# Token-first ordering of the FFN tail and of the last attention output product, with the next stage's token-0 transposes issued earlier

A Trainium2 kernel in raw Bass, reviewed for correctness before it was run.

## The reference

~~~python
import jax, jax.numpy as jnp
from jax import lax
import numpy as np
import math
D_MODEL = 1024
BATCH = 1
SEQ = 256
DEPTH = 1
CHUNK = 64
MEM_LEN = 256
FOX_HEADS = 8
FOX_HEAD_DIM = 64
FOX_WIDTH = FOX_HEADS * FOX_HEAD_DIM
POOL_WIDTH = D_MODEL - FOX_WIDTH
POOL_WINDOWS = (2, 4, 8, 16)
POOL_GROUPS = len(POOL_WINDOWS)
POOL_GROUP_DIM = POOL_WIDTH // POOL_GROUPS
IN_COLS = 3 * FOX_WIDTH + POOL_WIDTH + FOX_HEADS
MEM_HEADS = 4
MEM_HEAD_DIM = 128
MEM_WIDTH = MEM_HEADS * MEM_HEAD_DIM
D_FF = ((-(-8 * D_MODEL // 3) + 255) // 256) * 256
Q_BLOCK = 128
EPS = 1e-6
def rmsnorm(x, g):
    xf = x.astype(jnp.float32)
    y = xf * lax.rsqrt(jnp.mean(xf * xf, axis=-1, keepdims=True) + EPS)
    return (y * g.astype(jnp.float32)).astype(x.dtype)
def forgetting_attention(q, k, v, f_logit):
    c = jnp.cumsum(jax.nn.log_sigmoid(f_logit.astype(jnp.float32)), axis=-1)
    scale = FOX_HEAD_DIM ** -0.5
    S = q.shape[2]
    outs = []
    for start in range(0, S, Q_BLOCK):
        end = start + Q_BLOCK
        qb = q[:, :, start:end]
        kb = k[:, :, :end]
        vb = v[:, :, :end]
        s = jnp.einsum('bhqd,bhkd->bhqk', qb, kb, preferred_element_type=jnp.float32) * scale
        s = s + c[:, :, start:end, None] - c[:, :, None, :end]
        qpos = start + jnp.arange(Q_BLOCK)
        kpos = jnp.arange(end)
        s = jnp.where(kpos[None, :] <= qpos[:, None], s, -jnp.inf)
        p = jax.nn.softmax(s, axis=-1)
        outs.append(jnp.einsum('bhqk,bhkd->bhqd', p.astype(vb.dtype), vb))
    return jnp.concatenate(outs, axis=2)
def multiscale_pool(p, w_pool, pool_scale):
    B, S, _ = p.shape
    pf = p.astype(jnp.float32).reshape(B, S, POOL_GROUPS, POOL_GROUP_DIM)
    cs = jnp.concatenate([jnp.zeros((B, 1, POOL_GROUPS, POOL_GROUP_DIM), jnp.float32),
                          jnp.cumsum(pf, axis=1)], axis=1)
    t = jnp.arange(S)
    outs = []
    for g, w in enumerate(POOL_WINDOWS):
        csg = cs[:, :, g]
        lower = jnp.pad(csg, ((0, 0), (w - 1, 0), (0, 0)))[:, :S]
        cnt = jnp.minimum(t + 1, w).astype(jnp.float32)[None, :, None]
        mixed = (csg[:, 1:] - lower) / cnt - pf[:, :, g]
        outs.append(jnp.einsum('bsc,cd->bsd', mixed, w_pool[g].astype(jnp.float32)))
    y = jnp.concatenate(outs, axis=-1) * pool_scale.astype(jnp.float32)
    return y.astype(p.dtype)
def head_split(t, n_heads, head_dim):
    B, S, _ = t.shape
    return t.reshape(B, S, n_heads, head_dim)
def first_inputs(seed: int = 0) -> dict:
    key = jax.random.key(seed)
    ks = jax.random.split(key, 24)
    f32 = jnp.float32
    D = D_MODEL
    def nrm(k, shape, fan_in):
        return jax.random.normal(k, shape, f32) * (fan_in ** -0.5)
    def gain(k, shape):
        return 1.0 + 0.05 * jax.random.normal(k, shape, f32)
    return {
        "x": jax.random.normal(ks[0], (BATCH, SEQ, D), f32),
        "mem": jax.random.normal(ks[1], (BATCH, MEM_LEN, D), f32),
        "g_mix": gain(ks[2], (DEPTH, D)),
        "w_in": nrm(ks[3], (DEPTH, D, IN_COLS), D),
        "b_forget": 3.0 + 0.5 * jax.random.normal(ks[4], (DEPTH, FOX_HEADS), f32),
        "g_q_fox": gain(ks[5], (DEPTH, FOX_HEAD_DIM)),
        "g_k_fox": gain(ks[6], (DEPTH, FOX_HEAD_DIM)),
        "w_pool": nrm(ks[7], (DEPTH, POOL_GROUPS, POOL_GROUP_DIM, POOL_GROUP_DIM), POOL_GROUP_DIM),
        "pool_scale": gain(ks[8], (DEPTH, POOL_WIDTH)),
        "w_out": nrm(ks[9], (DEPTH, D, D), D),
        "g_mem_q": gain(ks[10], (DEPTH, D)),
        "g_mem_kv": gain(ks[11], (DEPTH, D)),
        "w_mem_q": nrm(ks[12], (DEPTH, D, MEM_WIDTH), D),
        "w_mem_kv": nrm(ks[13], (DEPTH, D, 2 * MEM_WIDTH), D),
        "g_q_mem": gain(ks[14], (DEPTH, MEM_HEAD_DIM)),
        "g_k_mem": gain(ks[15], (DEPTH, MEM_HEAD_DIM)),
        "w_mem_out": nrm(ks[16], (DEPTH, MEM_WIDTH, D), MEM_WIDTH),
        "g_ffn": gain(ks[17], (DEPTH, D)),
        "w_gate_up": nrm(ks[18], (DEPTH, D, 2 * D_FF), D),
        "w_down": nrm(ks[19], (DEPTH, D_FF, D), D_FF),
    }
def first_block(x, mem, g_mix, w_in, b_forget, g_q_fox, g_k_fox, w_pool, pool_scale, w_out,
              g_mem_q, g_mem_kv, w_mem_q, w_mem_kv, g_q_mem, g_k_mem, w_mem_out,
              g_ffn, w_gate_up, w_down):
    B, S, _ = x.shape
    h = x
    for l in range(DEPTH):
        xn = rmsnorm(h, g_mix[l])
        z = jnp.einsum('bsd,dc->bsc', xn, w_in[l])
        q = z[..., :FOX_WIDTH]
        k = z[..., FOX_WIDTH:2 * FOX_WIDTH]
        v = z[..., 2 * FOX_WIDTH:3 * FOX_WIDTH]
        p_in = z[..., 3 * FOX_WIDTH:3 * FOX_WIDTH + POOL_WIDTH]
        f_logit = z[..., 3 * FOX_WIDTH + POOL_WIDTH:] + b_forget[l]
        q = rmsnorm(head_split(q, FOX_HEADS, FOX_HEAD_DIM), g_q_fox[l]).transpose(0, 2, 1, 3)
        k = rmsnorm(head_split(k, FOX_HEADS, FOX_HEAD_DIM), g_k_fox[l]).transpose(0, 2, 1, 3)
        v = head_split(v, FOX_HEADS, FOX_HEAD_DIM).transpose(0, 2, 1, 3)
        fox = forgetting_attention(q, k, v, f_logit.transpose(0, 2, 1))
        fox = fox.transpose(0, 2, 1, 3).reshape(B, S, FOX_WIDTH)
        pool = multiscale_pool(p_in, w_pool[l], pool_scale[l])
        h = h + jnp.einsum('bsc,cd->bsd', jnp.concatenate([fox, pool], axis=-1), w_out[l])
        hn = rmsnorm(h, g_mem_q[l])
        mn = rmsnorm(mem, g_mem_kv[l])
        mq = rmsnorm(head_split(jnp.einsum('bsd,dc->bsc', hn, w_mem_q[l]), MEM_HEADS, MEM_HEAD_DIM), g_q_mem[l])
        mkv = jnp.einsum('bmd,dc->bmc', mn, w_mem_kv[l])
        mk = rmsnorm(head_split(mkv[..., :MEM_WIDTH], MEM_HEADS, MEM_HEAD_DIM), g_k_mem[l])
        mv = head_split(mkv[..., MEM_WIDTH:], MEM_HEADS, MEM_HEAD_DIM)
        sc = jnp.einsum('bshd,bmhd->bhsm', mq, mk, preferred_element_type=jnp.float32) * (MEM_HEAD_DIM ** -0.5)
        pm = jax.nn.softmax(sc, axis=-1).astype(mv.dtype)
        mo = jnp.einsum('bhsm,bmhd->bshd', pm, mv).reshape(B, S, MEM_WIDTH)
        h = h + jnp.einsum('bsc,cd->bsd', mo, w_mem_out[l])
        hn = rmsnorm(h, g_ffn[l])
        gu = jnp.einsum('bsd,df->bsf', hn, w_gate_up[l])
        act = jax.nn.silu(gu[..., :D_FF]) * gu[..., D_FF:]
        h = h + jnp.einsum('bsf,fd->bsd', act, w_down[l])
    return h
DEPTH_2 = 2
N_A_LAYERS = DEPTH_2 // 2
N_B_LAYERS = DEPTH_2 - N_A_LAYERS
HEAD_DIM = 64
N_HEADS = D_MODEL // (2 * HEAD_DIM)
D_FF_2 = 2816
CONV_WIDTH = 3
NORM_EPS = 1e-6
def rmsnorm_2(x, g):
    xf = x.astype(jnp.float32)
    y = xf * lax.rsqrt(jnp.mean(xf * xf, axis=-1, keepdims=True) + NORM_EPS)
    return (y * g.astype(jnp.float32)).astype(x.dtype)
def swiglu(x, w_gu, w_down):
    gate, up = jnp.split(x @ w_gu, 2, axis=-1)
    return (jax.nn.silu(gate) * up) @ w_down
def short_gated_conv(xn, w_in, conv_k, w_out):
    b_gate, c_gate, z = jnp.split(xn @ w_in, 3, axis=-1)
    u = c_gate * z
    rhs = conv_k[:, None, :].astype(u.dtype)
    conv = lax.conv_general_dilated(
        u, rhs, window_strides=(1,), padding=[(CONV_WIDTH - 1, 0)],
        dimension_numbers=('NWC', 'WIO', 'NWC'), feature_group_count=u.shape[-1])
    return (b_gate * conv) @ w_out
def alibi_slopes(n_heads):
    return 2.0 ** (-8.0 * jnp.arange(1, n_heads + 1, dtype=jnp.float32) / n_heads)
def shared_kv(h, kv_norm_g, w_kv):
    Bsz, S, _ = h.shape
    k_flat, v_flat = jnp.split(rmsnorm_2(h, kv_norm_g) @ w_kv, 2, axis=-1)
    k = k_flat.reshape(Bsz, S, N_HEADS, 2, HEAD_DIM)
    v = v_flat.reshape(Bsz, S, N_HEADS, 2 * HEAD_DIM)
    return k, v
def diff_attention(xn, k, v, w_q, lam_params, subln_g, w_o, lambda_init):
    Bsz, S, _ = xn.shape
    q = (xn @ w_q).reshape(Bsz, S, N_HEADS, 2, HEAD_DIM)
    lp = lam_params.astype(jnp.float32)
    lam = jnp.exp(jnp.sum(lp[0] * lp[1])) - jnp.exp(jnp.sum(lp[2] * lp[3])) + lambda_init
    scale = HEAD_DIM ** -0.5
    n_blocks = S // Q_BLOCK
    q_blocks = q.reshape(Bsz, n_blocks, Q_BLOCK, N_HEADS, 2, HEAD_DIM).swapaxes(0, 1)
    slopes = alibi_slopes(N_HEADS)
    kpos = jnp.arange(S)
    def one_block(args):
        q_blk, start = args
        qpos = start + jnp.arange(Q_BLOCK)
        dist = (qpos[:, None] - kpos[None, :]).astype(jnp.float32)
        s = jnp.einsum('bqhcd,bkhcd->bhcqk', q_blk, k,
                       preferred_element_type=jnp.float32) * scale
        s = s - slopes[None, :, None, None, None] * dist
        s = jnp.where(dist >= 0, s, -jnp.inf)
        p = jax.nn.softmax(s, axis=-1)
        a = p[:, :, 0] - lam * p[:, :, 1]
        return jnp.einsum('bhqk,bkhe->bqhe', a, v)
    o = lax.map(one_block, (q_blocks, jnp.arange(n_blocks) * Q_BLOCK))
    o = o.swapaxes(0, 1).reshape(Bsz, S, N_HEADS, 2 * HEAD_DIM).astype(jnp.float32)
    o = o * lax.rsqrt(jnp.mean(o * o, axis=-1, keepdims=True) + NORM_EPS)
    o = o * subln_g.astype(jnp.float32) * (1.0 - lambda_init)
    return o.reshape(Bsz, S, N_HEADS * 2 * HEAD_DIM).astype(xn.dtype) @ w_o
def second_inputs(seed: int = 0) -> dict:
    key = jax.random.key(seed)
    ks = jax.random.split(key, 16)
    D = D_MODEL
    nrm = lambda k, shape, fan_in: jax.random.normal(k, shape, jnp.float32) * fan_in ** -0.5
    x = jax.random.normal(ks[0], (BATCH, SEQ, D), jnp.float32)
    ffn_w_gu = nrm(ks[1], (DEPTH_2, 2, D, 2 * D_FF_2), D)
    ffn_w_down = nrm(ks[2], (DEPTH_2, 2, D_FF_2, D), D_FF_2)
    norm_g = 1.0 + 0.05 * jax.random.normal(ks[3], (DEPTH_2, 6, D), jnp.float32)
    conv_w_in = nrm(ks[4], (N_A_LAYERS, D, 3 * D), D)
    conv_k = nrm(ks[5], (N_A_LAYERS, CONV_WIDTH, D), CONV_WIDTH)
    conv_w_out = nrm(ks[6], (N_A_LAYERS, D, D), D)
    kv_norm_g = 1.0 + 0.05 * jax.random.normal(ks[7], (D,), jnp.float32)
    w_kv = nrm(ks[8], (D, 2 * D), D)
    attn_w_q = nrm(ks[9], (N_B_LAYERS, D, D), D)
    attn_lambda = 0.1 * jax.random.normal(ks[10], (N_B_LAYERS, 4, HEAD_DIM), jnp.float32)
    attn_subln_g = 1.0 + 0.05 * jax.random.normal(ks[11], (N_B_LAYERS, 2 * HEAD_DIM), jnp.float32)
    attn_w_o = nrm(ks[12], (N_B_LAYERS, D, D), D)
    return {"x": x, "ffn_w_gu": ffn_w_gu, "ffn_w_down": ffn_w_down, "norm_g": norm_g,
            "conv_w_in": conv_w_in, "conv_k": conv_k, "conv_w_out": conv_w_out,
            "kv_norm_g": kv_norm_g, "w_kv": w_kv, "attn_w_q": attn_w_q,
            "attn_lambda": attn_lambda, "attn_subln_g": attn_subln_g, "attn_w_o": attn_w_o}
def second_block(x, ffn_w_gu, ffn_w_down, norm_g, conv_w_in, conv_k, conv_w_out,
              kv_norm_g, w_kv, attn_w_q, attn_lambda, attn_subln_g, attn_w_o):
    h = x
    k = v = None
    for l in range(DEPTH_2):
        g = norm_g[l]
        if l == N_A_LAYERS:
            k, v = shared_kv(h, kv_norm_g, w_kv)
        h = h + 0.5 * rmsnorm_2(swiglu(rmsnorm_2(h, g[0]), ffn_w_gu[l, 0], ffn_w_down[l, 0]), g[1])
        xn = rmsnorm_2(h, g[2])
        if l < N_A_LAYERS:
            mix = short_gated_conv(xn, conv_w_in[l], conv_k[l], conv_w_out[l])
        else:
            j = l - N_A_LAYERS
            lambda_init = 0.8 - 0.6 * math.exp(-0.3 * l)
            mix = diff_attention(xn, k, v, attn_w_q[j], attn_lambda[j],
                                 attn_subln_g[j], attn_w_o[j], lambda_init)
        h = h + rmsnorm_2(mix, g[3])
        h = h + 0.5 * rmsnorm_2(swiglu(rmsnorm_2(h, g[4]), ffn_w_gu[l, 1], ffn_w_down[l, 1]), g[5])
    return h
def setup_inputs(seed=0):
    out = dict(first_inputs(seed))
    for name, value in second_inputs(seed + 1).items():
        if name != "x":
            out[name + "_2"] = value
    return out
def reference(
    x, mem, g_mix, w_in, b_forget, g_q_fox, g_k_fox, w_pool, pool_scale, w_out, g_mem_q,
    g_mem_kv, w_mem_q, w_mem_kv, g_q_mem, g_k_mem, w_mem_out, g_ffn, w_gate_up, w_down,
    ffn_w_gu_2, ffn_w_down_2, norm_g_2, conv_w_in_2, conv_k_2, conv_w_out_2, kv_norm_g_2,
    w_kv_2, attn_w_q_2, attn_lambda_2, attn_subln_g_2, attn_w_o_2,
):
    x = first_block(
        x, mem, g_mix, w_in, b_forget, g_q_fox, g_k_fox, w_pool, pool_scale, w_out, g_mem_q,
        g_mem_kv, w_mem_q, w_mem_kv, g_q_mem, g_k_mem, w_mem_out, g_ffn, w_gate_up, w_down,
    )
    return second_block(
        x, ffn_w_gu_2, ffn_w_down_2, norm_g_2, conv_w_in_2, conv_k_2, conv_w_out_2, kv_norm_g_2,
        w_kv_2, attn_w_q_2, attn_lambda_2, attn_subln_g_2, attn_w_o_2,
    )
_drawn_inputs = setup_inputs
def setup_inputs(seed=0):
    import zlib
    import numpy as np
    out = dict(_drawn_inputs(seed))
    spreads = {}
    factors = {'g_q_fox': 3.135,
     'g_k_fox': 3.151,
     'g_mem_q': 6.713,
     'g_mem_kv': 4.337,
     'g_q_mem': 6.553,
     'g_k_mem': 6.325,
     'g_ffn': 5.26,
     'kv_norm_g_2': 28.392,
     'attn_subln_g_2': 39.512,
     'norm_g_2': 6.601,
     'attn_lambda_2': 8.0}
    for name, (base, spread) in spreads.items():
        noise = np.random.default_rng([zlib.crc32(name.encode()), seed]).standard_normal(out[name].shape)
        drawn = base * np.exp(spread * noise) if base else spread * noise
        out[name] = __import__('jax').numpy.asarray(drawn.astype(out[name].dtype))
    for name, factor in factors.items():
        out[name] = (out[name] * factor).astype(out[name].dtype)
    return out
~~~

## The kernel before

This version passed the check below.

Parts that the change does not touch are left out, as marked.

~~~python
import math
from contextlib import ExitStack
import numpy as np
import concourse.bass as bass
from concourse import mybir
F32 = mybir.dt.float32
F32R = mybir.dt.float32r
ALU = mybir.AluOpType
ACT = mybir.ActivationFunctionType
AX = mybir.AxisListType
P = 128
S = 256
TOKS = S // P
D = 1024
KD = D // P
HALF = 512
FOX_H, FOX_DH = 8, 64
MEM_H, MEM_DH = 4, 128
DIFF_H, DIFF_DH = 8, 64
FF = 2816
FJ = FF // 256
WINDOWS = (2, 4, 8, 16)
EPS = 1e-6
NEG = -1.0e37
RING = 3
UNIT = 2048
U_IN, U_MK, U_OUT, U_MV0, U_MQ, U_MV1, U_MO = 0, 8, 10, 14, 15, 17, 18
U_FFN = (20, 65, 126, 171, 232)
U_CIN, U_COUT = 110, 122
U_K, U_Q0, U_V0, U_Q1, U_V1, U_O = 216, 220, 222, 224, 226, 228
UNITS = 277
SQUARES = 4
GROUPS = SQUARES + 3
FFN_OPS = [("N0a", 0), ("N0b", 0), ("N1a", 0), ("N1b", 0)]
# ... lines 35 to 39 left out
OP = {name: i for i, name in enumerate(FFN_OPS)}
FFN_UNITS = len(FFN_OPS)
SUMS = ((1, "T1"), (1, "T2"), (2, "T1"), (2, "T2"), (3, "T1"), (3, "T2"), (3, "T4"))
# ... lines 43 to 55 left out
LOADED = [u for u in range(UNITS) if not is_product(u)]
LOAD = {u: i for i, u in enumerate(LOADED)}
APART = (U_CIN + 1,) + tuple(u + 1 for u in U_FFN)
def home(u):
    return RING if u in APART else u % RING
XT_ORDER = [("x", 8), ("mq", 8), ("ffn0", 8), ("ffn1", 8), ("cin", 8),
            ("cout", 8), ("ffn2", 8), ("ffn3", 8), ("ffn4", 8)]
XT = {}
TD = {}
# ... lines 65 to 72 left out
CHUNKS = dict(XT_ORDER)
ST = {n: i for i, n in enumerate(["h0", "mem", "h1", "h2", "h3", "y0", "h4", "y1", "h5", "y2", "h6", "y3",
                                  "h7", "y4", "h8", "y5"])}
MEAN = {n: 4.0 if n in ("y0", "y2", "y3", "y5") else 1.0 for n in ST}
TOK1 = {n: i + 1 for i, n in enumerate(["ffn1", "cin", "ffn3", "q", "out"])}
H_UP = {n: i for i, n in enumerate(["mq", "ffn0", "ffn1", "cin", "ffn2", "ffn3", "q", "ffn4", "out"])}
# ... lines 79 to 83 left out
G_MIX, G_MEMKV, G_MEMQ, G_FFN, G_KV, G_POOL, G_SUB, G_QF, G_KF, G_QM, G_KM = (
    120, 128, 136, 144, 152, 160, 164, 165, 166, 167, 168)
G_ROWS2 = 49
G_ONE = 169
def n2(layer, i):
    return G_N2 + (layer * 6 + i) * KD
def build(nc, a, out):
    lambda_init = 0.8 - 0.6 * math.exp(-0.3)
    SUB_M = 1.0 / (1.0 - lambda_init) ** 2
    slopes = [2.0 ** (-8.0 * (h + 1) / DIFF_H) for h in range(DIFF_H)]
    ctx = ExitStack()
    with ctx:
        def sb(name, shape, dt=F32):
            return ctx.enter_context(nc.sbuf_tensor(name, shape, dt))
        def sem(name):
            return ctx.enter_context(nc.semaphore(name))
# ... lines 100 to 106 left out
        Z = sb("Z", [P, TOKS, 4 * HALF])
        QT = sb("QT", [P, 8, S])
        KT = sb("KT", [P, 8, S])
        VD = sb("VD", [P, TOKS, D])
# ... lines 111 to 132 left out
        CK = 64 + FOX_H
        SQ = tmp[:, :, :].rearrange("p t c -> p (t c)")
# ... lines 135 to 144 left out
        SS = sb("row_squares", [P, len(ST), TOKS, 2])
        SV = sb("row_var", [P, len(ST), TOKS])
        RS = sb("row_rstd", [P, len(ST), TOKS])
        HS = sb("head_squares", [P, 5, 16])
        HV = sb("head_var", [P, 5, 16])
        HR = sb("head_rstd", [P, 5, 16])
# ... lines 151 to 167 left out
        WB = {"B11": Z[:, 0, :], "B12": Z[:, 1, :], "B21": QT[:, :, :].rearrange("p c t -> p (c t)"),
              "B22": nat[:, :, :].rearrange("p t c -> p (t c)")}
        WT = {"T1": KT[:, :, :].rearrange("p c t -> p (c t)"), "T2": VD[:, :, :].rearrange("p t c -> p (t c)"),
              "T3": WB["B12"]}
        WT["T4"] = WT["T2"]
        OPERAND = {"P1": "B11", "P2": "B21", "P3": "B22", "P4": "T4", "P5": "T1", "P6": "T2", "P7": "T3"}
# ... lines 174 to 178 left out
        PAD = 8
# ... lines 180 to 191 left out
        B = [ctx.enter_context(nc.psum_tensor(f"B{i}", [P, HALF], F32)) for i in range(6)]
        T = [ctx.enter_context(nc.psum_tensor(f"T{i}", [P, HALF], F32)) for i in range(2)]
        PAIR = [(B[0], B[1]), (B[2], B[3]), (B[4], B[5])]
        TURN = [T[0], T[1], B[4], B[5]]
        TURN_LATE = [T[0], T[1], B[2], B[3]]
        TURN_MEM = [T[1], B[5], B[4], B[2]]
        def turn_banks(name):
            return {"ffn0": TURN_MEM, "ffn4": TURN_LATE}.get(name, TURN)
        GU = PAIR[2]
        ROUND = [(T[1], B[4], B[5]), (B[5], T[1], B[4]), (B[4], B[5], T[1])]
# ... lines 202 to 205 left out
        FILL = PAIR[1]
        OUTP = (PAIR[0], PAIR[1])
        MQB, MVB = PAIR[0], PAIR[1]
        MO0, MO1 = (B[2], B[3]), (B[0], B[1])
        MOP = ((MO0[0], MO1[0]), (MO0[1], MO1[1]))
        F0 = (B[3], B[0])
        AO = (PAIR[0], PAIR[2])
# ... lines 213 to 279 left out
        M_S, M_X, M_E, M_R = FOX_H, 2 * FOX_H, 2 * FOX_H, FOX_H
        D_S, D_X, D_E, D_R = M_S + MEM_H, M_X + MEM_H, M_E + 2 * MEM_H, M_R + MEM_H
        HT_QF, HT_KF, HT_KM, HT_QM, HT_KD, HT_QD = 0, 1, 2, 3, 4, 6
        FEED_U, FEED_B = (1, 2, 5, 6), (3, 4, 7, 8)
        EV_IN, EV_MEMKV, EV_CIN, EV_K, EV_Q0, EV_V0, EV_Q1, EV_V1 = 0, 4, 6, 12, 14, 15, 16, 17
        EV_P = EV_IN + 3
        SLOTS = ((2, 3), (3, 2), (1, 1), (2, 1), (1, 1), (2, 1), (1, 1), (1, 3))
        HN_D = 5
        FILL_Q, FILL_V = ((3, 3), (3, 4)), ((2, 3), (3, 3), (2, 1), (2, 0))
        @block.sync
        def _(sp):
# ... lines 291 to 300 left out
            def block_in(name, p, w_gu):
# ... lines 302 to 304 left out
                for i in (0, 2):
                    sp.dma_start(r[:, i:i + 2, :], gu[:, k0 + i:k0 + i + 2, col:col + HALF]).then_inc(b_in[name], 16)
            def ffn(f, w_gu, w_dn, first_blocks=None, next_gu=None):
                u0 = U_FFN[f]
                gu = w_gu.rearrange("(k p) f -> p k f", p=P)
                def up(name):
# ... lines 311 to 314 left out
                    load(u, [(r[:, :, 0:256], gu[:, k0:k0 + 4, j * 256:j * 256 + 256]),
                             (r[:, :, 256:512], gu[:, k0:k0 + 4, j * 256 + FF:j * 256 + FF + 256])])
                def down(name, p=0):
                    u, d = u0 + OP[name, p], down_block(name, p)
                    rows = w_dn[d * 256:d * 256 + 256, :].rearrange("(k p) f -> p k f", p=P)
# ... lines 320 to 593 left out
        def _(act):
# ... lines 595 to 625 left out
            def h_squares(stat, reader, t):
                waits = [(in_x[t], 16)] * 2 if reader == "x" else [(h_up, h_ready(reader, t, half)) for half in range(2)]
                tok_squares(stat, lambda t, half: h[:, t, half * HALF:half * HALF + HALF], t, waits)
            def sum_squares(stat, reader, u_last, late_split=None, gain=0, pairs=PAIR, early=4):
                tok_squares(stat, lambda t, half: pairs[half][t][:, :], 0,
                            [sum_done(reader, u_last, 0, half) for half in range(2)])
# ... lines 632 to 634 left out
                tok_squares(stat, lambda t, half: pairs[half][t][:, :], 1,
                            [sum_done(reader, u_last, 1, half) for half in range(2)])
            def turned(name, gain_cols, u0, squares=lambda t: None, k0=0):
                turned_hi(name, gain_cols, 0, k0)
                squares(0)
# ... lines 640 to 646 left out
            def head_square(n, src, e):
# ... lines 648 to 651 left out
                act.activation(SQ[:, :].rearrange("p (t c) -> p t c", t=2), src, ACT.Square).then_inc(hn_sq, 1)
            def heads_out(n, dst, gain_col=None, scale=1.0, bank=T[0]):
                act.wait_ge(ht, 2 * n + 1)
                g = scale if gain_col is None else gains[:, gain_col:gain_col + 1]
# ... lines 656 to 670 left out
            def fox_queries_out():
# ... lines 672 to 677 left out
                ins.then_inc(ht_a, 1)
            def probs_out(r0, i, cols, bank=None):
                act.wait_ge(at_r, r0 + i + 1)
                if i >= 2:
# ... lines 682 to 839 left out
            def copy_t1(f):
                act.wait_ge(t1_in, 32 * f + 64)
                act.activation(WT["T2"], WT["T1"], ACT.Copy).then_inc(t2_copy, 1)
            def ffn(f, stat, reader, gain, k0=0, kv=False):
                u0 = U_FFN[f]
                if f:
# ... lines 846 to 980 left out
            def conv_hi(p):
                act.wait_ge(conv_x, p + 1)
                act.wait_ge(w_used, U_CIN + 11 if p < 2 else U_CIN + 12)
                act.activation(xhi[:, 2 * p:2 * p + 2, :], convx[:, 2 * p:2 * p + 2, :], ACT.Copy).then_inc(xt_hi, 2)
            split_at(U_CIN + 3)
# ... lines 986 to 1110 left out
        def _(dve):
# ... lines 1112 to 1135 left out
            def turned_lo(name, gain_cols, t, k0=0, k1=KD):
                for k in range(k0, min(k1, CHUNKS[name])):
# ... lines 1138 to 1141 left out
                    dve.scalar_tensor_tensor(out=xlo[:, k, x], in0=turn_banks(name)[k // 2][:, (k % 2) * P:(k % 2) * P + P],
                                             scalar=gains[:, g:g + 1], in1=xhi[:, k, x].bitcast(F32),
                                             op0=ALU.mult, op1=ALU.subtract).then_inc(xt_lo, 1)
            def turned(name, gain_cols, u0, update=lambda t: None, late_split=None, between=lambda: None):
                update(0)
                if late_split == "before":
# ... lines 1148 to 1156 left out
            def evac(e, u_last, dst, pair, stat):
                dve.wait_ge(w_used, u_last + 1)
                dve.wait_ge(rstd, 2 * ST[stat] + 2)
                dve.tensor_scalar(dst, pair[1][:, :], RS[:, ST[stat], 1:2], None, ALU.mult).then_inc(ev_d, 1)
            def head_sum(n, heads, dh):
                dve.wait_ge(hn_sq, n + 1)
                dve.tensor_reduce(HS[:, n, 0:TOKS * heads], SQ[:, :].rearrange("p (h d) -> p h d", d=dh), AX.X, ALU.add)\
                    .then_inc(hn_sum, 1)
            def head_scale(n, x, heads, dh):
                dve.wait_ge(hn_r, n + 1)
                v = x.rearrange("p t (h d) -> p t h d", d=dh)
                for t in range(TOKS):
                    r = HR[:, n, t * heads:(t + 1) * heads].unsqueeze(2).to_broadcast([P, heads, dh])
                    dve.tensor_tensor(v[:, t], v[:, t], r, ALU.mult).then_inc(hn_x, 1)
            def heads_out(n, dst, gain_col=None, scale=1.0, bank=T[1]):
                dve.wait_ge(ht, 2 * n + 2)
                g = scale if gain_col is None else gains[:, gain_col:gain_col + 1]
# ... lines 1174 to 1212 left out
            def fill_evac(unit, dst, stat):
                dve.wait_ge(w_used, unit + 1)
                dve.wait_ge(rstd, 2 * ST[stat] + 2)
                dve.tensor_scalar(dst, FILL[1][:, :], RS[:, ST[stat], 1:2], None, ALU.mult).then_inc(ev_d, 1)
            def widest_window():
                src = poolT[3]
# ... lines 1219 to 1257 left out
            for g, dh in ((G_QF, FOX_DH), (G_QM, MEM_DH)):
                dve.tensor_scalar(gains[:, g:g + 1], gains[:, g:g + 1], dh ** -0.5, None, ALU.mult).then_inc(gain_ok, 1)
            dve.wait_ge(gain_ok, 6)
            dve.wait_ge(wf_hi_s, 1)
# ... lines 1262 to 1375 left out
            def mem_max(t, g):
                dve.wait_ge(at_s, M_S + 2 * t + g + 1)
                col = MEM_H * t + 2 * g
                dve.tensor_reduce(nmax[:, col:col + 2], B[4 + g][:, :].rearrange("p (h c) -> p h c", h=2), AX.X, ALU.max,
                                  negate=True).then_inc(at_x, 1)
            def mem_sums(t):
                c = slice(MEM_H * t, MEM_H * t + MEM_H)
# ... lines 1383 to 1410 left out
            dve.wait_ge(rstd, 2 * ST["mem"] + 2)
            dve.tensor_scalar(memV[:, 1, :], MVB[1][:, :], RS[:, ST["mem"], 1:2], None, ALU.mult).then_inc(ev_d, 1)
            dve.wait_ge(ht, 2 * HT_QM + 2)
            dve.tensor_scalar(QT[:, 0:4, P:2 * P], T[0][:, :].rearrange("p (c t) -> p c t", c=4), gains[:, G_QM:G_QM + 1],
                              None, ALU.mult).then_inc(ht_d, 1)
            mem_out(0)
            mem_max(1, 0)
# ... lines 1418 to 1429 left out
            split_at(22)
            def kv_round_lo(r):
                t, k0 = r // 2, 4 * (r % 2)
                dve.wait_ge(kv_hi, r + 1)
# ... lines 1434 to 1454 left out
            def ffn(f, stat, reader, gain, update=lambda t: None, kv=False):
# ... lines 1456 to 1532 left out
                for p in range(1, SQUARES):
# ... lines 1534 to 1538 left out
                    block("P6", p)
                    if p not in ADDED_T4:
                        weight_sum("T4", f, p)
                    block("P3", p)
                    block("P7", p)
                    act_out(2 * p)
                    weights("Da", p - 1)
                    act_out(2 * p + 1)
                    block("P2", p)
                    result("C22", p)
                    block("P4", p)
                    result("C12", p)
                    if p + 1 < SQUARES:
                        weight_sum("T1", f, p + 1)
                    weights("Db", p - 1)
                    result("C11", p)
                weights("N2a")
                square_act(SQUARES - 1, 0)
                weights("N2b")
                square_act(SQUARES - 1, 1)
                next_sum("T1")
                weights("Da", SQUARES - 1)
                next_sum("T2")
                act_out(2 * SQUARES)
                act_out(2 * SQUARES + 1)
                weights("Db", SQUARES - 1)
                act_of(GROUPS - 1, GU)
                if kv:
                    kv_round_lo(0)
                weights("DN2")
                act_out(FJ - 1)
                if kv:
                    kv_round_lo(1)
                split_at(u0 + FFN_UNITS)
                if kv:
                    kv_round_lo(2)
                    kv_round_lo(3)
                split_at(u0 + FFN_UNITS + 1)
            ffn(0, "h2", "ffn0", G_FFN)
            ffn(1, "h3", "ffn1", n2(0, 0), lambda t: h_update("ffn1", U_FFN[0] + FFN_UNITS - 1, t))
            turned("cin", lambda k: n2(0, 2) + k, U_CIN, lambda t: post_update(0, "y0", "cin", t))
            def conv_evac(g):
                evac(EV_CIN + g, U_CIN + 2 * g + 1, conv_places[g][:, 1, :], PAIR[g % 3], "h4")
            def conv_taps(p):
                dve.wait_ge(conv_u, p + 1)
                for w in (1, 0):
                    for k in (2 * p, 2 * p + 1):
                        if w == 0 and k == 2 * p:
                            dve.wait_ge(dve_step, steps[0])
                        g = gains[:, G_CONV + 8 * w + k:G_CONV + 8 * w + k + 1]
                        ins = dve.scalar_tensor_tensor(out=convx[:, k, :], in0=uT[:, k % 4, w:w + S], scalar=g,
                                                       in1=convx[:, k, :], op0=ALU.mult, op1=ALU.add)
                    if w:
                        steps[0] += 1
                        ins.then_inc(dve_step, 1)
                ins.then_inc(conv_c, 1)
            def conv_gate(p):
                dve.wait_ge(conv_t, FEED_B[p])
                dve.wait_ge(conv_c, p + 1)
                x = convx[:, 2 * p:2 * p + 2, :]
                dve.tensor_tensor(x, T[p % 2][:, :].rearrange("p (k t) -> p k t", k=2), x, ALU.mult).then_inc(conv_x, 1)
            def conv_lo(p):
                k = slice(2 * p, 2 * p + 2)
                dve.wait_ge(xt_hi, XT["cout"] + 2 * p + 2)
                dve.tensor_tensor(xlo[:, k, :], convx[:, k, :], xhi[:, k, :].bitcast(F32), ALU.subtract)\
                    .then_inc(xt_lo, 2)
            split_at(U_CIN + 3)
            conv_evac(0)
            for g in (1, 2, 3):
                split_at(U_CIN + 2 * g + 2, U_CIN + 2 * g + 3)
                if g == 1:
                    dve.memset(uT[:, :, 0:2], 0.0).then_inc(pads_ok, 1)
                if g == 3:
                    conv_taps(0)
                conv_evac(g)
            split_at(U_CIN + 10)
            conv_taps(1)
            conv_gate(0)
            split_at(U_CIN + 11)
            conv_gate(1)
            conv_evac(4)
# ... lines 1620 to 1629 left out
            split_at(*range(U_COUT + 2, U_COUT + 6))
            ffn(2, "h5", "ffn2", n2(0, 4), lambda t: post_update(1, "y1", "ffn2", t))
            ffn(3, "h6", "ffn3", n2(1, 0), lambda t: post_update(2, "y2", "ffn3", t), kv=True)
            def q_round_lo(j):
                dve.wait_ge(q_hi, j + 1)
# ... lines 1635 to 1640 left out
            def queries_out(g, bank):
                dve.wait_ge(ht, 2 * (HT_QD + g) + 2)
                for c in (2, 3):
                    ins = dve.tensor_scalar(QT[:, 4 * g + c, :], bank[:, (c - 2) * S:(c - 1) * S],
                                            DIFF_DH ** -0.5 / slopes[4 * g + c], None, ALU.mult)
                ins.then_inc(ht_d, 1)
            post_update(3, "y3", "q", 0)
# ... lines 1648 to 1748 left out
            split_at(U_O + 4, U_O + 5)
            ffn(4, "h8", "ffn4", n2(1, 4), lambda t: post_update(4, "y4", "ffn4", t, AO))
            for t in range(TOKS):
                post_update(5, "y5", "out", t)
        @block.tensor
        def _(pe):
            def turn(name, t, j, src, waits):
                for w in waits(t, j // 2):
                    pe.wait_ge(*w)
# ... lines 1758 to 1775 left out
            def group(u, banks):
                k_unit(u, banks, 0)
                k_unit(u + 1, banks, 4)
            def first_group(u, name, banks, src, waits, halves=False, tok0=None, turned=False, turn_at=(5, 7)):
                for j in range(0 if turned else 2 if halves else 4):
                    turn(name, 0, j, src, waits)
                if u == U_IN:
                    keep_warm(8)
                for t in range(TOKS):
                    for k in range(KD):
# ... lines 1786 to 1795 left out
                        if halves and t == 0 and k == 3:
                            turn(name, 0, 2, src, waits)
                            turn(name, 0, 3, src, waits)
                        if t == 0 and k in turn_at:
                            turn(name, 1, 2 * turn_at.index(k), src, waits)
                            turn(name, 1, 2 * turn_at.index(k) + 1, src, waits)
            def last_group(u, banks, nxt):
                for t in range(TOKS):
                    for k in range(KD):
                        if t and k == KD - 1:
                            for j in range(4):
                                turn(nxt, 0, j, h, h_waits(nxt))
                        if t == 0 and k % 4 == 0:
                            pe.wait_ge(w_lo, u + k // 4 - 1)
# ... lines 1810 to 1812 left out
                        if t == 0 and k in (0, KD - 1):
                            ins.then_inc(tok0_done, 1)
            def h_waits(reader):
                return lambda t, half: [(h_up, h_ready(reader, t, half))]
            def evacuated(e):
# ... lines 1818 to 1838 left out
            def fill(n0, n1):
                for n in range(n0, n1):
# ... lines 1841 to 1857 left out
                    elif m == 11:
                        ins.then_inc(fill_tok0, 1)
            def causal_turn(i, src, done, bank=None):
                for b in range(3):
                    ins = pe.transpose((T[i % 2] if bank is None else bank)[:, b * P:b * P + P], src[:, b * P:b * P + P],
                                       ident[:, :])
                ins.then_inc(done, 1)
            def causal_values(i, out0, out1, v):
                pe.matmul(out0, pT[i % 2][:, 0:P], v[:, 0, :], start=True, stop=True)
                pe.matmul(out1, pT[i % 2][:, P:2 * P], v[:, 0, :], start=True, stop=False)
                pe.matmul(out1, pT[i % 2][:, 2 * P:3 * P], v[:, 1, :], start=False, stop=True).then_inc(at_v, 1)
            def fox_scores(i):
                c, q = i // 2, qz_g[0][:, i % 2, i // 2, :]
# ... lines 1871 to 2000 left out
            pe.wait_ge(mix_lo, 1)
            out_part(U_OUT + 2, OUTP[0], 0, 0).then_inc(tok0_done, 1)
            pe.wait_ge(hn_x, 6)
            heads_turn(HT_KM, nat[:, :, HALF:D], PAIR[2])
            pe.wait_ge(w_lo, U_OUT + 2)
            out_part(U_OUT + 3, OUTP[1], 0, 0).then_inc(tok0_done, 1)
            pe.wait_ge(mix_lo, 2)
            out_part(U_OUT + 2, OUTP[0], 1, 0).then_inc(w_used, 1)
            t_free_heads(HT_KM)
            for j in range(4):
                turn("mq", 0, j, h, h_waits("mq"))
            out_part(U_OUT + 3, OUTP[1], 1, 0).then_inc(w_used, 1)
            def mem_values_product(t, u, k0):
# ... lines 2014 to 2059 left out
            def mem_out(t, half):
# ... lines 2061 to 2063 left out
                for k in range(4):
                    ins = product(MOP[half][t], (U_MO + half) % RING, columns(k), k, t, k == 0, k == 3)
                ins.then_inc(w_used if t else tok0_done, 1)
            def ffn0_first(t, k):
                u = U_FFN[0]
# ... lines 2069 to 2076 left out
            for k in range(KD):
                queries(0, k)
                if k in (4, 5):
                    turn("mq", 1, 2 * k - 8, h, h_waits("mq"))
                    turn("mq", 1, 2 * k - 7, h, h_waits("mq"))
            mem_values_product(1, U_MV0, 0).then_inc(w_used, 1)
            for k in range(KD):
# ... lines 2084 to 2106 left out
            mem_values(1)
            turn("ffn0", 0, 0, h, h_waits("ffn0"))
            turn("ffn0", 0, 1, h, h_waits("ffn0"))
            turn("ffn0", 0, 2, h, h_waits("ffn0"))
            turn("ffn0", 0, 3, h, h_waits("ffn0"))
            mem_out_turn(1)
            ffn0_first(0, 0)
# ... lines 2114 to 2116 left out
            for k in range(2, KD):
                if k >= 6:
                    turn("ffn0", 1, 2 * (k - 6), h, h_waits("ffn0"))
                    turn("ffn0", 1, 2 * (k - 6) + 1, h, h_waits("ffn0"))
                ffn0_first(0, k)
            for k in range(KD):
                ffn0_first(1, k)
            def kv_round(r):
                t, k0 = r // 2, 4 * (r % 2)
                if r:
# ... lines 2127 to 2130 left out
            def ffn(f, reader, waits, kv=False, turned=False, nxt=None):
                u0 = U_FFN[f]
                if f:
                    first_group(u0, reader, PAIR[0], h, waits, turned=turned)
                def up_unit(name):
                    u, k0 = u0 + OP[name, 0], 4 * (name[-1] == "b")
# ... lines 2137 to 2141 left out
                def block(name, p):
                    u = u0 + OP[name, p]
                    xb, yb, zb = square_banks(p)
                    bank, k0, t, sums = {
                        "P1": (xb, 0, 0, False), "P5": (zb, 4, 1, True), "P6": (xb, 0, 0, True), "P3": (zb, 4, 0, True),
                        "P7": (xb, 0, 1, True), "P2": (yb, 4, 0, False), "P4": (xb, 4, 1, False)}[name]
                    first = name in ("P1", "P5", "P2")
                    hi, lo = (yhi, ylo) if sums else (xhi, xlo)
# ... lines 2150 to 2153 left out
                    ins.then_inc(w_used, 1)
                def down_part(d, u, t, half):
                    hi, lo = act_parts(d)
                    slot = home(u)
# ... lines 2158 to 2164 left out
                    return ins
                def down_ready(name, p):
                    u, d = u0 + OP[name, p], down_block(name, p)
                    pe.wait_ge(w_lo, u - 1)
                    pe.wait_ge(act_lo, FJ * f + d + 1)
                    return d, u
                def down(name, p=0, between=lambda: None):
                    d, u = down_ready(name, p)
                    for t in range(TOKS):
                        if t:
                            between()
                        for half in range(2):
                            ins = down_part(d, u, t, half)
                    ins.then_inc(w_used, 1)
                def turn_act(d, g, c0=0):
# ... lines 2180 to 2194 left out
                for p in range(SQUARES):
# ... lines 2196 to 2201 left out
                    pe.wait_ge(snap, m + 1)
                    block("P6", p)
                    if p:
                        turn_act(2 * p, 1 + p)
                        turn_act(2 * p + 1, 1 + p, 256)
                    pe.wait_ge(snap, m + 2)
                    block("P3", p)
                    pe.wait_ge(snap, m + 3)
                    block("P7", p)
                    if p:
                        down("Da", p - 1)
                        pe.wait_ge(act_lo, FJ * f + 2 * p + 2)
                        block("P2", p)
                    else:
                        down("D0")
                    pe.wait_ge(c_ok, m + 1)
                    block("P4", p)
                    if p:
                        down("Db", p - 1)
                    else:
                        down("D1")
                pe.wait_ge(c_ok, 3 * SQUARES * (f + 1))
                up_unit("N2a")
                turn_act(2 * SQUARES, 1 + SQUARES)
                turn_act(2 * SQUARES + 1, 1 + SQUARES, 256)
                up_unit("N2b")
                if kv:
                    pe.wait_ge(act_lo, FJ * f + 2 * SQUARES + 2)
                    kv_round(0)
                down("Da", SQUARES - 1)
                turn_act(FJ - 1, GROUPS - 1)
                if kv:
                    kv_round(1)
                down("Db", SQUARES - 1, (lambda: kv_round(2)) if kv else (lambda: None))
                if kv:
                    kv_round(3)
                d, u = down_ready("DN2", 0)
                down_part(d, u, 0, 0).then_inc(tok0_done, 1)
                down_part(d, u, 0, 1).then_inc(tok0_done, 1)
                down_part(d, u, 1, 0).then_inc(tok1_half, 1)
                if nxt:
                    for j in range(4):
                        turn(nxt, 0, j, h, h_waits(nxt))
                down_part(d, u, 1, 1).then_inc(w_used, 1)
            ffn(0, "ffn0", h_waits("ffn0"), nxt="ffn1")
            ffn(1, "ffn1", h_waits("ffn1"), turned=True)
            first_group(U_CIN, "cin", PAIR[0], h, h_waits("cin"))
            def conv_feed(p, is_b):
                if not is_b:
                    pe.wait_ge(conv_p, p // 2 + 1)
                    src = Z[:, :, 512:1024] if p < 2 else Z[:, :, 1536:2048]
                    if p >= 2:
                        pe.wait_ge(conv_x, p - 1)
                else:
                    evacuated(EV_CIN + (0 if p < 2 else 5))
                    src = Z[:, :, 0:512] if p < 2 else nat[:, :, 512:1024]
                    pe.wait_ge(conv_u, p + 1)
                for k in range(2):
                    c = (2 * p + k) % 4 * P
                    for t in range(TOKS):
                        ins = pe.transpose(T[p % 2][:, (2 * k + t) * P:(2 * k + t) * P + P], src[:, t, c:c + P],
                                           ident[:, :])
                ins.then_inc(conv_t, 1)
            group(U_CIN + 2, PAIR[1])
            group(U_CIN + 4, PAIR[2])
            evacuated(EV_CIN)
            k_unit(U_CIN + 6, PAIR[0], 0)
            conv_feed(0, False)
            k_unit(U_CIN + 7, PAIR[0], 4)
            conv_feed(1, False)
            conv_feed(0, True)
            evacuated(EV_CIN + 1)
            k_unit(U_CIN + 8, PAIR[1], 0)
            conv_feed(1, True)
            k_unit(U_CIN + 9, PAIR[1], 4)
            evacuated(EV_CIN + 2)
            k_unit(U_CIN + 10, PAIR[2], 0)
            conv_feed(2, False)
            conv_feed(3, False)
            k_unit(U_CIN + 11, PAIR[2], 4)
            evacuated(EV_CIN + 3)
            for k in range(KD):
                if k % 4 == 0:
                    pe.wait_ge(w_lo, U_COUT + k // 4 - 1)
                if k % 2 == 0:
                    pe.wait_ge(xt_lo, XT["cout"] + k + 2)
                for t in range(TOKS):
                    ins = product(PAIR[0][t], (U_COUT + k // 4) % RING, columns(k), k, t, k == 0, k == KD - 1)
                if k % 4 == 3:
                    ins.then_inc(w_used, 1)
                if k < 2:
                    conv_feed(k + 2, True)
            last_group(U_COUT + 2, PAIR[1], "ffn2")
            ffn(2, "ffn2", h_waits("ffn2"), turned=True)
            ffn(3, "ffn3", h_waits("ffn3"), kv=True)
            def q_round(j):
                if j >= 2:
                    pe.wait_ge(q_lo, j - 1)
                for k in (2 * j, 2 * j + 1):
                    for t in range(TOKS):
                        ins = pe.transpose(T[j % 2][:, (2 * (k % 2) + t) * P:(2 * (k % 2) + t) * P + P],
                                           h[:, t, k * P:k * P + P], ident[:, :])
                ins.then_inc(q_t, 1)
            def triples(u, banks, n0, n1, hi, lo):
                for n in range(n0, n1):
                    m = n % 8
                    k, t = n // 8 * 4 + m // 2, m % 2
                    if m == 0:
                        pe.wait_ge(w_lo, u + n // 8 - 1)
                    ins = product(banks[t], (u + n // 8) % RING, columns(k), k, t, k == 0, k == KD - 1, hi, lo)
                    if m == 7:
                        ins.then_inc(w_used, 1)
            def out_heads(half, k, t):
                u = U_O + half + (0 if k < 4 else 2)
                ins = product(AO[half][t], u % RING, columns(k), k, t, k == 0, k == KD - 1)
                if k == KD - 1 or k == 3 and t:
                    ins.then_inc(w_used if t else tok0_done, 1)
            def heads_pair(p):
                pe.wait_ge(at_o, 4 + p + 1)
                if p:
                    pe.wait_ge(ao_lo, p)
                for c in range(2):
                    for t in range(TOKS):
                        ins = pe.transpose(T[1][:, (2 * c + t) * P:(2 * c + t) * P + P],
                                           nat[:, t, (2 * p + c) * P:(2 * p + c) * P + P], ident[:, :])
                ins.then_inc(ao_t, 1)
            def diff_scores(c):
                if c >= DIFF_H:
# ... lines 2330 to 2334 left out
                for t, lo, width in ((0, 0, P), (1, P, S)):
                    for m in range(2):
                        r = slice(64 * m, 64 * m + 64)
                        ins = pe.matmul(B[4 + m][:, lo:lo + width], QT[r, c, t * P:t * P + P], KT[r, c, 0:width],
                                        start=True, stop=True)
                        if t:
                            ins.then_inc(at_s, 1)
# ... lines 2342 to 2372 left out
            def fill(i, part):
# ... lines 2374 to 2384 left out
                if i == 5 and part == 1:
# ... lines 2386 to 2388 left out
                    for k in (0, 1):
                        out_heads(0, k, 0)
                        out_heads(0, k, 1)
                        if k == 0:
                            heads_pair(1)
                elif i == 6:
                    if part == 0:
                        pe.wait_ge(ao_lo, 2)
                    for k in ((3,) if part else (2,)):
                        out_heads(0, k, 0)
                        out_heads(0, k, 1)
                elif i == 7:
                    if part == 0:
                        pe.wait_ge(w_lo, U_O)
                    pe.wait_ge(at_e, D_E + 30 + 2 * part)
                    for k in ((2, 3) if part else (0, 1)):
                        out_heads(1, k, 0)
            def turn_late_queries(b):
                for c in range(2):
# ... lines 2408 to 2419 left out
                if i == 1:
                    evacuated(EV_V0)
                if i and i != 5:
                    diff_values(i - 1)
                if i == 4:
                    pe.wait_ge(ht_a, HT_QD + 3)
                    heads_pair(0)
                fill(i, 1)
                if i == 5:
                    evacuated(EV_V1)
                    diff_values(4)
                pe.wait_ge(at_a, 2 * i + 2)
                if i:
                    pe.wait_ge(at_c, D_R + i)
                causal_turn(i, probs[2 * i % 4], at_r, T[0])
                if i == 7:
                    heads_pair(2)
            for k in (0, 1):
                out_heads(1, k, 1)
            diff_values(DIFF_H - 1)
            for k in (2, 3):
                out_heads(1, k, 1)
            pe.wait_ge(ao_lo, 3)
            pe.wait_ge(w_lo, U_O + 1)
            for k in (4, 5):
                out_heads(0, k, 0)
            pe.wait_ge(w_lo, U_O + 2)
            for k in (4, 5):
                out_heads(1, k, 0)
            heads_pair(3)
            for k in (4, 5):
                out_heads(0, k, 1)
            pe.wait_ge(ao_lo, 4)
            for t in range(TOKS):
                for k in (6, 7):
                    out_heads(0, k, t)
            for k in (6, 7):
                out_heads(1, k, 0)
            for k in range(4, KD):
                out_heads(1, k, 1)
            ffn(4, "ffn4", h_waits("ffn4"))
_INS = ["x", "mem", "g_mix", "w_in", "b_forget", "g_q_fox", "g_k_fox", "w_pool", "pool_scale", "w_out", "g_mem_q",
        "g_mem_kv", "w_mem_q", "w_mem_kv", "g_q_mem", "g_k_mem", "w_mem_out", "g_ffn", "w_gate_up", "w_down",
        "ffn_w_gu_2", "ffn_w_down_2", "norm_g_2", "conv_w_in_2", "conv_k_2", "conv_w_out_2", "kv_norm_g_2",
        "w_kv_2", "attn_w_q_2", "attn_lambda_2", "attn_subln_g_2", "attn_w_o_2"]
def constants():
    p, t = np.arange(P), np.arange(S)
    ones = np.float32(1.0)
    tri = np.stack([(j * P + p[:, None] <= t[None, :]) for j in range(TOKS)], axis=1).astype(np.float32)
    q = np.concatenate([np.zeros(P), np.full(S, P)])
    k = np.concatenate([np.arange(P), np.arange(S)])
    gap = (q[None, :] + p[:, None] - k[None, :]).astype(np.float32)
    sel = np.zeros((64 + FOX_H, FOX_H, P), np.float32)
    for i in range(FOX_H):
        sel[i, i, :] = sel[64 + i, i, :] = -ones
    cnt = np.stack([1.0 / np.minimum(np.arange(16) + 1, w) for w in WINDOWS]).astype(np.float32)
    return {
        "c_ident": np.eye(P, dtype=np.float32),
        "c_tri": tri,
        "c_mask": np.where(gap >= 0, 0.0, NEG).astype(np.float32),
        "c_dist": np.where(gap >= 0, -gap, NEG).astype(np.float32),
        "c_sel": sel,
        "c_cnt": np.ascontiguousarray(np.broadcast_to(cnt, (P, 4, 16))),
    }
def kernel(**inputs):
    import concourse.bacc as bacc
    from concourse.bass_utils import run_bass_kernel_spmd
    nc = bacc.Bacc("TRN2", target_bir_lowering=False, num_devices=1)
    arrays, args = {}, {}
    for name, value in [(n, inputs[n]) for n in _INS] + list(constants().items()):
        v = np.ascontiguousarray(value)
        arrays[f"in_{name}"] = v
        args[name] = nc.dram_tensor(f"in_{name}", v.shape, mybir.dt.from_np(v.dtype), kind="ExternalInput").ap()
    out = nc.dram_tensor("out_0", (1, S, D), F32, kind="ExternalOutput").ap()
# ... lines 2494 to 2497 left out
~~~

## The change

The aim is to finish token block 0 of each FFN result sooner, so that its row squares, norm and residual update run while the tensor engine still has token-1 work. In the FFNs without the key/value rounds, the last two down blocks are interleaved: both for token 0, then both for token 1. The `nxt` and `turned` scheme, which issues the next stage's token-0 transposes before the last token-1 product, is extended to `cin`, `ffn3` and `ffn4`. In the key/value FFN, the vector engine takes round 2 before the next weight split.

~~~diff
--- before.py
+++ after.py
@@ -1568,11 +1568,11 @@
                 weights("DN2")
                 act_out(FJ - 1)
                 if kv:
                     kv_round_lo(1)
+                    kv_round_lo(2)
                 split_at(u0 + FFN_UNITS)
                 if kv:
-                    kv_round_lo(2)
                     kv_round_lo(3)
                 split_at(u0 + FFN_UNITS + 1)
             ffn(0, "h2", "ffn0", G_FFN)
             ffn(1, "h3", "ffn1", n2(0, 0), lambda t: h_update("ffn1", U_FFN[0] + FFN_UNITS - 1, t))
@@ -2231,22 +2231,30 @@
                 down("Da", SQUARES - 1)
                 turn_act(FJ - 1, GROUPS - 1)
                 if kv:
                     kv_round(1)
-                down("Db", SQUARES - 1, (lambda: kv_round(2)) if kv else (lambda: None))
-                if kv:
+                    down("Db", SQUARES - 1, lambda: kv_round(2))
                     kv_round(3)
-                d, u = down_ready("DN2", 0)
-                down_part(d, u, 0, 0).then_inc(tok0_done, 1)
-                down_part(d, u, 0, 1).then_inc(tok0_done, 1)
+                    d, u = down_ready("DN2", 0)
+                    down_part(d, u, 0, 0).then_inc(tok0_done, 1)
+                    down_part(d, u, 0, 1).then_inc(tok0_done, 1)
+                else:
+                    d0, v = down_ready("Db", SQUARES - 1)
+                    down_part(d0, v, 0, 0)
+                    down_part(d0, v, 0, 1)
+                    d, u = down_ready("DN2", 0)
+                    down_part(d, u, 0, 0).then_inc(tok0_done, 1)
+                    down_part(d, u, 0, 1).then_inc(tok0_done, 1)
+                    down_part(d0, v, 1, 0)
+                    down_part(d0, v, 1, 1).then_inc(w_used, 1)
                 down_part(d, u, 1, 0).then_inc(tok1_half, 1)
                 if nxt:
                     for j in range(4):
                         turn(nxt, 0, j, h, h_waits(nxt))
                 down_part(d, u, 1, 1).then_inc(w_used, 1)
             ffn(0, "ffn0", h_waits("ffn0"), nxt="ffn1")
-            ffn(1, "ffn1", h_waits("ffn1"), turned=True)
-            first_group(U_CIN, "cin", PAIR[0], h, h_waits("cin"))
+            ffn(1, "ffn1", h_waits("ffn1"), turned=True, nxt="cin")
+            first_group(U_CIN, "cin", PAIR[0], h, h_waits("cin"), turned=True)
             def conv_feed(p, is_b):
                 if not is_b:
                     pe.wait_ge(conv_p, p // 2 + 1)
                     src = Z[:, :, 512:1024] if p < 2 else Z[:, :, 1536:2048]
@@ -2291,10 +2299,10 @@
                     ins.then_inc(w_used, 1)
                 if k < 2:
                     conv_feed(k + 2, True)
             last_group(U_COUT + 2, PAIR[1], "ffn2")
-            ffn(2, "ffn2", h_waits("ffn2"), turned=True)
-            ffn(3, "ffn3", h_waits("ffn3"), kv=True)
+            ffn(2, "ffn2", h_waits("ffn2"), turned=True, nxt="ffn3")
+            ffn(3, "ffn3", h_waits("ffn3"), kv=True, turned=True)
             def q_round(j):
                 if j >= 2:
                     pe.wait_ge(q_lo, j - 1)
                 for k in (2 * j, 2 * j + 1):
@@ -2449,16 +2457,22 @@
             heads_pair(3)
             for k in (4, 5):
                 out_heads(0, k, 1)
             pe.wait_ge(ao_lo, 4)
-            for t in range(TOKS):
+            for half in range(2):
                 for k in (6, 7):
-                    out_heads(0, k, t)
+                    out_heads(half, k, 0)
             for k in (6, 7):
-                out_heads(1, k, 0)
-            for k in range(4, KD):
+                out_heads(0, k, 1)
+            for k in (4, 5):
                 out_heads(1, k, 1)
-            ffn(4, "ffn4", h_waits("ffn4"))
+            turn("ffn4", 0, 0, h, h_waits("ffn4"))
+            turn("ffn4", 0, 1, h, h_waits("ffn4"))
+            out_heads(1, 6, 1)
+            turn("ffn4", 0, 2, h, h_waits("ffn4"))
+            turn("ffn4", 0, 3, h, h_waits("ffn4"))
+            out_heads(1, 7, 1)
+            ffn(4, "ffn4", h_waits("ffn4"), turned=True)
 _INS = ["x", "mem", "g_mix", "w_in", "b_forget", "g_q_fox", "g_k_fox", "w_pool", "pool_scale", "w_out", "g_mem_q",
         "g_mem_kv", "w_mem_q", "w_mem_kv", "g_q_mem", "g_k_mem", "w_mem_out", "g_ffn", "w_gate_up", "w_down",
         "ffn_w_gu_2", "ffn_w_down_2", "norm_g_2", "conv_w_in_2", "conv_k_2", "conv_w_out_2", "kv_norm_g_2",
         "w_kv_2", "attn_w_q_2", "attn_lambda_2", "attn_subln_g_2", "attn_w_o_2"]
~~~

## The check

The check is the build for the chip, then a run in the instruction-level simulator with its race detector on. The run must end, and the outputs must be finite and agree with the reference within bounds. The ways it can end:

A. it passes
B. a data race: two accesses to the same memory (SBUF, PSUM or DRAM) that nothing orders, a PSUM bank conflict among them
C. a semaphore race: a wait that different increments can meet, or an increment or clear that is not ordered with a wait and can change what the wait sees
D. deadlock or hang: instructions wait on each other for ever, whether the build finds the cycle, the simulator stops, or the run times out
E. NaN or inf turns up in an output or on the way
F. wrong values: finite, but they differ from the reference by more than the check allows
G. a read of memory that was never written or still holds another tile's data, or an access out of bounds
H. the build refuses the kernel: no space, an operand or instruction that the hardware rules do not allow, or a check of the builder such as low-precision accumulation
I. the chip stops the program with an error

## The review, before the run

**Deadlock in the FFN tail: the least trusted place.** `down_ready("DN2", 0)` now runs while Db's token-1 half is outstanding. Db's `w_used` increment therefore comes after the waits on DN2's `w_lo` and on `act_lo` at `FJ * f + 11`. A cycle needs one of those two to depend on Db being finished.
- Weights: each FFN has 45 units, with Da, Db and DN2 at u0+42, u0+43 and u0+44. DN2 shares `u % 3` with u0+41 (N2b), which is already finished.
- Activation: blocks 8 and 9 are both live before Da, since the kv path waits for `2 * SQUARES + 2` there. So there are at least two slots. Block 10 should reuse block 8's slot, which Da freed. The writer's wait is in omitted lines, so this is inferred.

**Early transposes for `cin` and `ffn3`.** `turn(nxt, 0, j, ...)` waits for `h_up` before DN2's last product.
- These updates are `post_update`, so they need the token-0 rstd. That must not wait for token 1.
- `last_group(U_COUT + 2, PAIR[1], "ffn2")` already does this with the `y1` post-norm. `sum_squares` handles token 0 before token 1.
- The vector engine first runs `split_at` on u0+45 and u0+46. Units 110 and 171 reuse Da's slots (107 and 168). Units 111 and 172 are in `APART`. Neither split needs DN2 finished.

**Early transposes for `ffn4`.** `split_at(U_O + 4, U_O + 5)` precedes the update.
- Unit 232 reuses slot 1 from unit 229, released at `out_heads(1, 3, 1)`. Unit 233 is in `APART`.
- Even a plain u-2 rule for 233 would need only `w_used` 231, which `out_heads(0, 7, 1)` supplies before the first turn.
- Both token-0 halves now finish before the turns, as the post-norm requires.

**Semaphore counts.**
- `w_used` still counts Db before DN2, and 230 before 231, once each.
- `tok0_done` still gets half 0 then half 1.
- `tok1_half` gets one increment per FFN, matching `TOK1`.
- All three counts move in tensor-engine program order.

**PSUM banks.**
- With the default `PAIR`, token 0 of the down results is in B0 and B2, and token 1 in B1 and B3. Reading token 0 while Db and DN2 write token 1 touches different banks.
- `TURN` is T0, T1, B4, B5. T0's last readers are closed by the `act_lo` wait for DN2. GU (B4, B5) is read before the last `turn_act`. FFN 0 already ran this sequence with `nxt="ffn1"`.
- For `ffn4`, `AO` is B0, B1, B4, B5 and `TURN_LATE` is T0, T1, B2, B3, so they are disjoint. T1's readers are covered by `ao_lo` 4, and the values banks by `at_o` in `heads_pair(3)`.

The Trainium skill's PSUM page says different engines collide per bank and quadrant. No new pair shares a bank.

**Operand reuse.** `turned_hi` for `ffn4` writes token-0 columns of `xhi` while `out_heads(1, 6, 1)` and `out_heads(1, 7, 1)` read token-1 columns. Every token-0 product precedes the turns on the in-order tensor engine. Db's weight slot is guarded by its own `w_used`, and `tok0_done` consumers touch result banks, `h` and statistics, not weight slots.

**Accumulation.** Each bank sees the same blocks in the same order (Db then DN2; k = 4, 5, 6, 7). Start and stop flags and rounding are unchanged. Transposes between matmuls go to other banks.

**Key/value path.** `kv_round_lo(2)` now precedes `split_at(216)`. It needs `kv_round(2)`, issued after Db's token 0. Nothing visible in that chain needs unit 216's low part. Unit 217 reuses Db's slot, but Db is finished whole on this path, and its split still comes last.

**Turn bookkeeping.** `cin`, `ffn3` and `ffn4` all get `turned=True` in `first_group`, so the four token-0 turns are issued exactly once. Token-1 turns stay at k = 5 and 7. The locals `d0`, `v`, `d` and `u` are set on the branch that uses them.

The remaining doubt is a hidden wait on the scalar, vector or sync queue that names Db's or the last output unit's `w_used`.

A 0.78, B 0.05, C 0.02, D 0.11, E 0.005, F 0.02, G 0.01, H 0.004, I 0.001

Forecast: A.

## The result

The version passed the check. It also gave the right result on a Trainium2 chip.

## Which parts matter

Each of these was run through the same check:

- the change without its part at lines 2235 to 2240 (from `down("Db", SQUARES - 1, (lambda: kv_round(2)) if kv else (lambda: None`) of the kernel before: passed the check
- the change without its part at lines 2247 to 2248 (from `ffn(1, "ffn1", h_waits("ffn1"), turned=True)`) of the kernel before: passed the check
- the change without its part at lines 2453 to 2460 (from `for t in range(TOKS):`) of the kernel before: passed the check

## Why

**Waits moved ahead of Db's release.** In the branch without key/value rounds, the tensor engine's code order is: Db's token-0 products, then `d, u = down_ready("DN2", 0)`, then `down_part(d0, v, 1, 1).then_inc(w_used, 1)`. The waiter now stands before Db's release. It would hang if DN2's `w_lo` or `act_lo` value needed that release.

- The weight side closes by count, if a split waits for no more than its slot's last user; that wait is in omitted lines. Each FFN has 45 units (65 − 20), and the visible order puts Da, Db and DN2 at u0+42, u0+43 and u0+44. With `u % RING`, DN2 takes the slot of u0+41, which is N2b, finished before Da.
- The activation side is partly in omitted lines. The passing run shows that block 10 does not wait for Db's release in this version.

A ring of two for these weights would put Da in DN2's slot, and Da is also finished before Db (not run). A wait on all of Db in the writer of block 10 would close a cycle (not run).

**Partial sums.** Token 0 gets Db for both halves, then DN2 with `tok0_done`. Token 1 gets Db for both halves, then DN2's half 0 with `tok1_half`, then DN2's last product with `w_used`. Every bank therefore still sees Db before DN2, and no "done" increment precedes the last addition to the bank it reports. Issuing DN2's token-1 half 0 before Db's would raise `tok1_half` on an unfinished sum (not run). `w_used` rises for Db and then for DN2, so its value still follows the unit number.

**Early transposes for `cin` and `ffn3`.** The four token-0 turns wait for `h_up` while DN2's token-1 half 1 is unissued. The token-0 update must not need that product. `tok0_done` already has both halves by then. On the vector engine, `split_at` for the next two units comes before the update: units 110 and 171 reuse the slots of 107 and 168 (both Da), and 111 and 172 are in `APART`.

Each caller passes `nxt` to one FFN and `turned=True` to the following `first_group` or `ffn`, so the turns are issued once. Leaving out `turned=True` would issue them twice (not run). The first group's token-1 products follow the token-1 turns at k = 5 and 7. Those turns wait for the token-1 update, which reads the old result in B1.

**`ffn4` turns.** `out_heads(half, k, 0)` for both halves comes first, so both `tok0_done` increments precede the turns. `AO` is B0, B1, B4, B5, and `TURN_LATE` is T0, T1, B2, B3. The transposes between `out_heads(1, 6, 1)` and `out_heads(1, 7, 1)` thus touch no accumulating bank. With `TURN` they would fall into B4 and B5, which hold half 1 (not run). `w_used` still reaches unit 230 at `out_heads(0, 7, 1)` and 231 at `out_heads(1, 7, 1)`.

**Parts left out.** With one part left out at a time, the change passed without the tail interleaving, without the `cin` early turns, and without the attention output reordering together with its `ffn4` early turns. These runs show that none of the three is needed for the other parts to pass this check. They do not show how close any part is to failing.

**Not settled.** The `kv_round_lo(2)` move and the `ffn2`/`ffn3` pair were not left out alone. The scalar and sync queues are mostly omitted, and so are parts of the vector queue. For hidden waits there, the pass of the whole version is the evidence, not a line of code.

## On a chip

A simulator pass covers one simulated run and what its race detector follows, while the PSUM page of the Trainium skill says that two engines meeting in one bank and quadrant can return wrong data on hardware, near the edge of the overlap even without an error. This version also gave the right result on a Trainium2 chip; how its timing varies between chip runs rests on nothing shown.

## The review in hindsight

The forecast was right. The step that decided it was placing DN2's waits against Db's late release and counting slots: "DN2 shares `u % 3` with u0+41 (N2b), which is already finished." The counts for units 110, 171 and 232 answered the same question for the early transposes as far as the printed lines go, and the `AO` against `TURN_LATE` comparison closed the question of the banks still accumulating.

The activation-slot argument was marked as inferred, and the visible code does not close it. At least one statement was firmer than its support: "T0's last readers are closed by the `act_lo` wait for DN2." The chain from those readers to `act_lo` runs through lines that are left out, so this too was an inference and should have been marked. The 0.11 on a hang matched the real remaining doubt, a hidden wait on another queue.

## What to carry to other kernels

When a product's second half is moved behind the waits of the next product, list everything those waits need and check that none of it needs the release that now comes later. Count ring slots with real unit numbers, separate slots included. When sums are interleaved by token, check for each bank that the increment reporting it follows its last addition. When transposes are slipped between accumulating products, compare the bank lists that this caller actually uses, and find the wait that puts each target bank's earlier readers before the transposes.
